# A change to a kernel

A Trainium2 kernel in raw Bass. Each change is traced through the code before it is run; then its result is given, and at the end why.

## The inputs

From the reference program:

~~~python
D_MODEL = 2048
BATCH = 1
SEQ = 256
DEPTH = 2
N_A_LAYERS = DEPTH // 2
N_B_LAYERS = DEPTH - N_A_LAYERS
Q_BLOCK = 128
ROPE_THETA = 10000.0
NORM_EPS = 1e-6
MLA_HEADS = 12
MLA_NOPE_DIM = 128
MLA_ROPE_DIM = 64
MLA_V_DIM = 128
Q_LORA_RANK = 512
KV_LORA_RANK = 512
DIFF_HEADS = 6
DIFF_HEAD_DIM = 128
DIFF_V_DIM = 2 * DIFF_HEAD_DIM
MEM_TOKENS = 256
MEM_HEADS = 4
MEM_HEAD_DIM = 128
D_FF = 5632
CONV_WIDTH = 3
A_IN_WIDTH = Q_LORA_RANK + KV_LORA_RANK + MLA_ROPE_DIM + MEM_HEADS * MEM_HEAD_DIM
B_IN_WIDTH = DIFF_HEADS * 2 * DIFF_HEAD_DIM + MEM_HEADS * MEM_HEAD_DIM
A_OUT_WIDTH = MLA_HEADS * MLA_V_DIM + MEM_HEADS * MEM_HEAD_DIM
B_OUT_WIDTH = DIFF_HEADS * DIFF_V_DIM + MEM_HEADS * MEM_HEAD_DIM
SHARED_KV_WIDTH = DIFF_HEADS * (2 * DIFF_HEAD_DIM + DIFF_V_DIM)
kernel_name = 'hybrid_mla_diffattn_yoco_convffn'
~~~

The reference program's inputs, by name, type and shape:

~~~text
x: float32 [1, 256, 2048]
mem: float32 [1, 256, 2048]
positions: int32 [1, 256]
a_attn_norm_pre: float32 [1, 2048]
a_w_in: float32 [1, 2048, 1600]
a_q_norm: float32 [1, 512]
a_w_uq: float32 [1, 512, 2304]
a_kv_norm: float32 [1, 512]
a_w_ukv: float32 [1, 512, 3072]
a_mem_norm: float32 [1, 2048]
a_w_mem_kv: float32 [1, 2048, 1024]
a_w_o: float32 [1, 2048, 2048]
a_attn_norm_post: float32 [1, 2048]
shared_kv_norm: float32 [2048]
shared_w_kv: float32 [2048, 3072]
b_attn_norm_pre: float32 [1, 2048]
b_w_in: float32 [1, 2048, 2048]
b_lambda_q1: float32 [1, 128]
b_lambda_k1: float32 [1, 128]
b_lambda_q2: float32 [1, 128]
b_lambda_k2: float32 [1, 128]
b_subln: float32 [1, 256]
b_mem_norm: float32 [1, 2048]
b_w_mem_kv: float32 [1, 2048, 1024]
b_w_o: float32 [1, 2048, 2048]
b_attn_norm_post: float32 [1, 2048]
ffn_norm_pre: float32 [2, 2048]
ffn_w_in: float32 [2, 2048, 11264]
ffn_conv_w: float32 [2, 3, 11264]
ffn_conv_b: float32 [2, 11264]
ffn_w_out: float32 [2, 5632, 2048]
ffn_norm_post: float32 [2, 2048]
~~~

## The kernel

This version passes the check below. Parts that the changes do not touch are left out, as marked.

~~~python
import math
from contextlib import ExitStack
import numpy as np
import concourse.bass as bass
from concourse import mybir
P = 128
F32 = mybir.dt.float32
F32R = mybir.dt.float32r
BF16 = mybir.dt.bfloat16
I32 = mybir.dt.int32
ALU = mybir.AluOpType
ACT = mybir.ActivationFunctionType
AX = mybir.AxisListType.X
S = 256
M = 256
TT = S // P
D = 2048
KC = D // P
AH, NOPE, RD = 12, 128, 64
LORA = 512
BH, HD, VD = 6, 128, 256
MH = 4
# ... lines 23 to 30 left out
R = 4
OUT_PIECES = (((0, 1024), (1024, 1536), (1536, 2048)),
              ((0, 512), (512, 1024), (1024, 1536), (1536, 2048)))
HOLD = R
AHEAD = 3
# ... lines 36 to 46 stand in the diff
        entries.append(("plain", tile, k, len(raws)))
        raws.append((tile, k, "entry", len(entries) - 1))
    def unit(half, p):
        r = len(raws)
        entries.extend((kind, 2 * half, p, r) for kind in ("left", "corner", "odd", "even"))
# ... lines 52 to 92 stand in the diff
UNITS = 2 * PAIRS
MEMA, MEMA_T = 0, 0
MEMB, MEMB_T = MEMA + 2 * DSTEPS, MEMA_T + 2
# ... lines 96 to 104 left out
SKV, SKV_T = OUT0 + OSTEPS, OUT0_T + 4
# ... lines 106 to 135 left out
KV_HEADS = 4
# ... lines 137 to 148 left out
def groups_before(phase, kind=None):
# ... lines 150 to 158 left out
def raw_no(s):
    if s < OUT0:
        return s
    if s < SKV:
        return OUT0 + OUT_ENTRIES[s - OUT0][3]
    if s < OUT1:
        return s - EXTRA
    return OUT1 - EXTRA + OUT_ENTRIES[s - OUT1][3]
# ... lines 167 to 172 left out
def val(const, per, i):
    return const if i is None else i * per + const
def program(nc, x_in, mem_in, positions, inv_freq, w, vec, out):
    with ExitStack() as ctx:
        sem = lambda name: ctx.enter_context(nc.semaphore(name))
        base = 16512
        def at(name, shape, dt, offset):
            return nc.alloc_sbuf_tensor_at(name, shape, dt, offset=base + offset)
        KB = 1024
        X0, XT0, RING0, KVB0, H0, M0 = 0, 16 * KB, 48 * KB, 96 * KB, 104 * KB, 192 * KB
        x = at("x", [P, TT, D], F32, X0)
        xT = at("xT", [P, 2, KC, S], F32R, XT0)
        xT_hi, xT_lo = xT[:, 0], xT[:, 1]
        w_raw = at("w_raw", [P, R, 1024], F32, RING0)
        w_hi = at("w_hi", [P, R, 1024], F32R, RING0 + 16 * KB)
        w_lo = at("w_lo", [P, R, 1024], F32R, RING0 + 32 * KB)
        w_sum = at("w_sum", [P, R, 1024], F32, RING0 + 32 * KB)
# ... lines 190 to 198 stand in the diff
        gain_f = at("gain_f", [P, D], F32, XT0 + 16 * KB)
        kmT_b = at("kmT_b", [P, MH, M], F32, KVB0)
        vm_b = at("vm_b", [P, 2, MH, P], F32, KVB0 + 4 * KB)
        mT_hi = at("mT_hi", [P, KC, M], F32R, H0)
        mT_lo = at("mT_lo", [P, KC, M], F32R, H0 + 16 * KB)
# ... lines 204 to 245 left out
        late_sum = at("late_sum", [P, 2, 512], F32, H0 + 52 * KB)
# ... lines 247 to 252 left out
        scratch = at("scratch", [P, 2, 4, S], F32, M0)
# ... lines 254 to 285 left out
        def out_slot(e):
            slot = OUT_SLOTS[e]
# ... lines 288 to 297 stand in the diff
            raw = w_raw[:, s % R, :].rearrange("p (h k n) -> p k h n", k=2, n=P)[:, kind]
            cols = slice(KV_HEADS * P * kind, KV_HEADS * P * (kind + 1))
            hi, lo = (b[:, s % R, cols].rearrange("p (h n) -> p h n", n=P) for b in (w_hi, w_lo))
            return raw, hi, lo
# ... lines 302 to 309 left out
        ps = ctx.enter_context(nc.psum_tensor("ps", [P, 8, 512], F32))
# ... lines 311 to 374 left out
        h_ready = sem("h_ready")
# ... lines 376 to 378 left out
        s_hi = sem("s_hi")
        s_lo = sem("s_lo")
        odd_sums = sem("odd_sums")
        even_sum = sem("even_sum")
        unit_sums = sem("unit_sums")
        fold_copied = sem("fold_copied")
# ... lines 385 to 390 stand in the diff
            ITEMS_A += [("mem", m)] + [("mla", 3 * m + k) for k in range(3)]
        T0_B = len(ITEMS_A)
# ... lines 393 to 400 left out
        def _(sp):
            def load(s, src, per=0, i=None, width=1024):
                if s >= R:
                    sp.wait_ge(lo_ready, val(s - R + 1, per, i))
# ... lines 405 to 407 left out
            def tile(s0, name, steps, n0, per=0, i=None, width=512, first=0):
                cols = slice(n0, n0 + width) if i is None else bass.ds(n0, width)
# ... lines 410 to 492 left out
        def _(pool):
# ... lines 494 to 502 left out
            def causal_rows(no):
                nc.gpsimd.memset(mask_row[:, :], 0.0).then_inc(mask_zeroed, 1)
                pool.wait_ge(mask_zeroed, no)
# ... lines 506 to 518 left out
            def gain_rows_of(name, dst, step):
                pool.wait_ge(step_used, step)
                pool.dma_start(dst[:, :], vec[name].partition_broadcast(P)).then_inc(gain_landed, 16)
            def x_leaves(pieces):
                pool.wait_ge(x_piece, pieces)
                pool.dma_start(x_kept, x[:, :, :].rearrange("p t n -> p (t n)")).then_inc(x_spilled, 16)
            def x_returns(s_out):
# ... lines 526 to 533 stand in the diff
            x_leaves(PIECES_IN1 + len(LAST_PIECES))
            gain_rows_of("ffn_post1", gain_f, OUT1)
            x_returns(OUT1)
        @blk.tensor
        def _(pe):
            def release(tile_no, per=0, i=None):
                if tile_no >= 2:
                    pe.wait_ge(pair_act, val(tile_no - 1, per, i))
                    pe.wait_ge(pair_dve, val(tile_no - 1, per, i))
            def product(s0, steps, tile_no, xhi, xlo, parts, width=512, chunks=2, per=0, i=None,
                        per_t=0, first_chunk=0, late=(), after=None, hold=0, lead=0, turn_done=None,
                        between=None, free_after=None):
# ... lines 546 to 551 left out
                for k, parts_now in turns:
                    single = k in early or k in held
                    part_no = parts.index(parts_now[0]) if single else None
                    if part_no in (None, 0):
                        pe.wait_ge(lo_ready, val(s0 + k + 1, per, i))
                    for step, part, semaphore, value in late:
                        if k == step and part == part_no:
                            pe.wait_ge(semaphore, value)
                    slot = (s0 + k) % R
                    for c in range(chunks):
# ... lines 562 to 566 left out
                        for mode, bank, o0, on, tok, cols in parts_now:
                            dst = ps[:, bank if bank >= 4 else pair + bank, o0:o0 + on]
                            first = n_ch == 0 and bank not in seen
# ... lines 570 to 602 left out
            def merged_product(s0, tile_no, base, per=0, i=None, per_t=0, late=(), after=None,
                               bank_free=()):
                release(tile_no, per_t, i)
                for k in range(DSTEPS):
                    pe.wait_ge(lo_ready, val(s0 + k + 1, per, i))
                    for step, semaphore, value in late:
                        if k == step:
                            pe.wait_ge(semaphore, value)
                    slot = (s0 + k) % R
                    blocks = [(c, m4, slice(512 * c + P * m4, 512 * c + P * (m4 + 1)))
                              for c in range(2) for m4 in range(4)]
                    end = k == DSTEPS - 1
# ... lines 615 to 734 left out
            def token_row(src, semaphore, no):
                pe.wait_ge(semaphore, no)
# ... lines 737 to 747 left out
            def unrotated_transpose(bank, buffer, rows, raw_no):
                pe.wait_ge(raw_ready, raw_no)
# ... lines 750 to 833 left out
            def mem_output(dst, vm, h, p):
                for k in range(2):
                    mm = nc.tensor.matmul(dst[:, 0:S], vm[:, k, h, :], p[:, 256 * k:256 * k + S],
# ... lines 837 to 842 stand in the diff
                    pe.wait_ge(pair_act, BQ_T + 2 + t // 2)
                    pe.wait_ge(pair_dve, BQ_T + 2 + t // 2)
# ... lines 845 to 920 left out
            def first_mem_product():
                banks, begun = ((0, 1), (2, 3)), set()
                for k in range(KC):
                    slot, g = (MEMA + k) % R, k // 2
# ... lines 925 to 1020 left out
            def out_product(s0, t0, layer, h_done, turn_done=None):
                begun = set()
                def terms(bank, xh, xl, wh, wl):
                    for q, (st, mv) in enumerate(((xh, wh), (xh, wl), (xl, wh))):
                        mm = nc.tensor.matmul(ps[:, bank, :], st, mv,
                                              start=bank not in begun and q == 0, stop=False,
                                              skip_group_check=True)
                    begun.add(bank)
                    return mm
                def plain(e, k, pair, tokens):
                    wh, wl, _ = out_slot(e)
                    for c in range(2):
                        cols = slice(512 * c, 512 * (c + 1))
                        for t in tokens:
# ... lines 1035 to 1066 stand in the diff
                                pe.wait_ge(pair_act, t0)
                                pe.wait_ge(pair_dve, t0)
                                pe.wait_ge(s_lo, (PAIRS // 2) * (layer + 1))
# ... lines 1070 to 1078 stand in the diff
                    held = range(last - (HOLD if half else 0), last)
                    for e in range(OUT_ENDS[2 * half], held.start):
                        pe.wait_ge(lo_ready, s0 + e + 1)
                        plain(e, OUT_ENTRIES[e][2], 0, range(TT)).then_inc(step_used, 1)
                    for t in range(TT):
                        for e in held:
                            if t == 0:
                                pe.wait_ge(lo_ready, s0 + e + 1)
                            mm = plain(e, OUT_ENTRIES[e][2], 0, [t])
# ... lines 1088 to 1094 left out
            def ffn_in(s_in, t_in, pieces, rstd_no):
# ... lines 1096 to 1114 left out
                def between(k):
# ... lines 1116 to 1140 left out
            def last_ffn_in(s_in, t_in, rstd_no):
# ... lines 1142 to 1146 left out
                def both_halves(k, banks_now, tok=every):
                    slot = (s_in + k) % R
# ... lines 1149 to 1157 left out
                def high_half(k, banks_now):
                    slot = (s_in + k) % R
# ... lines 1160 to 1231 left out
            def skv_first_tile():
                release(SKV_T)
                pair, started = 2 * (SKV_T % 2), set()
                def terms(k, t, x_part, w_part):
                    slot = (SKV + k) % R
                    for c in range(2):
                        mm = nc.tensor.matmul(ps[:, pair + t, :], x_part[:, 2 * k + c, tok_t[t]],
                                              w_part[:, slot, 512 * c:512 * (c + 1)],
                                              start=t not in started, stop=False,
                                              skip_group_check=True)
                        started.add(t)
                    return mm
# ... lines 1244 to 1258 left out
                for k in range(LEAD):
# ... lines 1260 to 1267 left out
                    terms(k, 1, xbT_lo, w_hi).then_inc(step_used, 1)
# ... lines 1269 to 1368 left out
            pe.wait_ge(e_ready, T0_B + BH + MH)
# ... lines 1370 to 1374 left out
        def _(act):
# ... lines 1376 to 1397 left out
            def split(s, per=0, i=None):
# ... lines 1399 to 1404 left out
                act.wait_ge(w_landed[s % R], val(16 * (raw_no(s) // R + 1), 16 * per // R, i))
                if s >= R:
                    act.wait_ge(step_used, val(s - R + 1, per, i))
# ... lines 1408 to 1413 left out
                if i is None and s < QLAT:
                    row = mem_gain_row(s)
                    for c in kept_kinds(s):
                        raw, hi, _ = kv_columns(s, c)
# ... lines 1418 to 1422 left out
                if i is None and UKV <= s < OA:
                    for c in range(2):
                        raw, hi, _ = kv_columns(s, c)
# ... lines 1426 to 1428 left out
                if i is None and gain_in_split(s):
                    for c in range(2):
                        cols, row = slice(512 * c, 512 * (c + 1)), gain_row(s, c)
# ... lines 1432 to 1477 left out
            def mem_hi(g):
                count["tr"] += 1
                act.wait_ge(tr_ready, count["tr"])
                nc.scalar.activation(mT_hi[:, 2 * g:2 * g + 2, :].rearrange("p c m -> p (c m)"),
                                     ps[:, 4 + g % 4, :], ACT.Copy).then_inc(tr_hi, 1)
# ... lines 1483 to 1500 left out
            def key_copies(j, banks, s_end):
                act.wait_ge(step_used, s_end)
                for c in range(2):
                    h0 = KV_HEADS * j + 2 * c
                    nc.scalar.activation(kT_a[:, h0:h0 + 2, :].rearrange("p h s -> p (h s)"),
                                         ps[:, banks[c], :], ACT.Copy).then_inc(pair_act, 1)
# ... lines 1507 to 1543 left out
            def to_turn(dst, src):
                return nc.scalar.activation(dst, src, ACT.Copy).then_inc(raw_ready, 1)
# ... lines 1546 to 1561 left out
            nc.scalar.activation(qmT_a[:, 0:2, :].rearrange("p h s -> p (h s)"),
                                 ps[:, 2 * (QMEM_T % 2), :], ACT.Copy).then_inc(pair_act, 1)
# ... lines 1564 to 1566 left out
            nc.scalar.activation(kp[:, 0, :], ps[:, 6, 0:S], ACT.Copy).then_inc(tr_copied, 1)
            def rotary_hi(j):
                count["tr"] += 1
                act.wait_ge(tr_ready, count["tr"])
                for n in range(KV_HEADS):
                    rows, cols = slice(RD * (n % 2), RD * (n % 2 + 1)), slice(S * (n // 2), S * (n // 2 + 1))
# ... lines 1573 to 1575 left out
            for j in range(AH // KV_HEADS):
# ... lines 1577 to 1581 left out
                for c in range(2):
                    h0 = KV_HEADS * j + 2 * c
                    nc.scalar.activation(qnT[:, h0:h0 + 2, :].rearrange("p h s -> p (h s)"),
                                         ps[:, (2, 0, 2)[j] + c, :], ACT.Copy).then_inc(pair_act, 1)
# ... lines 1586 to 1677 left out
            def late_high_halves():
                act.wait_ge(late_landed, 16 * LATE)
                for c in range(LATE):
                    a = nc.scalar.activation(late_hi[:, c, :], late_raw[:, c, :], ACT.Copy,
                                             scale=gcol[:, late_row(c):late_row(c) + 1])
                a.then_inc(late_split, 1)
            def late_copy(u, bank):
                act.wait_ge(late_done, u + 1)
                nc.scalar.activation(late_sum[:, u, :], ps[:, bank, :], ACT.Copy,
                                     scale=rstd_m[:, u:u + 1]).then_inc(late_out, 1)
# ... lines 1688 to 1694 stand in the diff
                    load_table(ACT.Sqrt)
                for j in range(3):
# ... lines 1697 to 1731 left out
            def square_x(t, half, pieces):
                if t == 0:
                    act.wait_ge(x_piece, pieces)
                cols = slice(1024 * half, 1024 * (half + 1))
# ... lines 1736 to 1761 left out
            def hand_over_to_last_ffn(last_tile, s_in, gain):
                def hi(g, t=None):
# ... lines 1764 to 1799 left out
            def hand_over_to_skv(last_tile):
                def hi(g, t=None):
# ... lines 1802 to 1829 left out
            def ffn_epilogues(layer, s_in, t_in, g_count):
                splits_to(s_in + CUT)
                def correction(i, j):
                    act.wait_ge(step_used, val(s_in + (j + 1) * DSTEPS, 2 * DSTEPS, i))
                    nc.scalar.activation((u_gate, u_value)[j][:, :, :],
                                         ps[:, 4 * j:4 * j + 4, S:2 * S], ACT.Copy).then_inc(pair_act, 1)
                def first_tap(i, j):
                    act.wait_ge(u_ready, val(2 * g_count + j + 1, 2, i))
                    for m4 in range(4):
                        ch = i * 4 + (m4 + j * FC)
                        a = nc.scalar.activation(
                            scratch[:, j, m4, :], (u_gate, u_value)[j][:, m4, :],
                            ACT.Identity, scale=conv[:, layer, 2, bass.ds(ch, 1)],
                            bias=conv[:, layer, 3, bass.ds(ch, 1)])
                    a.then_inc(tap_ready, 1)
                def gate(i):
                    act.wait_ge(pair_dve, val(t_in + 1, 2, i))
                    nc.scalar.activation(scratch[:, 0], scratch[:, 0],
                                         ACT.Gelu_apprx_tanh).then_inc(gate_ready, 1)
                def hi_half(i):
                    act.wait_ge(h_ready, val(g_count + 1, 1, i))
                    nc.scalar.activation(hT_hi[:, bass.ds(i * 4, 4), :], scratch[:, 1],
# ... lines 1852 to 1860 stand in the diff
                        for j in range(2):
                            for k in range(DSTEPS):
                                split(s_in + j * DSTEPS + k + CUT, 2 * DSTEPS, i)
                                ahead = k + CUT + 1 - DSTEPS
                                if ahead == 3:
                                    correction(i, j)
                                if ahead == 4:
                                    first_tap(i, j)
                                if ahead == 7 and j == 0:
# ... lines 1870 to 1876 stand in the diff
            hand_over_to_ffn(last_tile, IN0, GAIN_ROWS["ffn_pre"], PIECES_IN0, 2 * (IN0_T % 2))
            ffn_epilogues(0, IN0, IN0_T, 0)
# ... lines 1879 to 1937 left out
            nc.scalar.activation(qmT_b[:, 0:2, :].rearrange("p h s -> p (h s)"),
                                 ps[:, 2 * ((BQ_T + 3) % 2), :], ACT.Copy).then_inc(pair_act, 1)
# ... lines 1940 to 1969 left out
        def _(dve):
            linked = [0]
            def link(ins, base=0):
                linked[0] += 1
                ins.then_inc(dve_link, 1)
                dve.wait_ge(dve_link, base + linked[0])
            n_split = [0]
            count = {"N": 0, "sq": 0, "std": 0, "gain": 0, "bank": 0}
            def out_split(s):
                s0, e, units = out_entry(s)
                kind, _, p, r = OUT_ENTRIES[e]
                hi, lo, sums_now = out_slot(e)
# ... lines 1982 to 1988 stand in the diff
                    nc.vector.tensor_tensor(lo, w_raw[:, r % R, :], hi.bitcast(F32), ALU.subtract)\
                        .then_inc(lo_ready, 1)
                else:
# ... lines 1992 to 2012 stand in the diff
                    out_split(s)
                    return
                if i is not None or s >= CHUNKED:
                    dve.wait_ge(hi_ready, val(s + 1, per, i))
                if i is None and UQ <= s < UKV:
                    for rotary in (False, True):
                        d = nc.vector.tensor_tensor(
                            uq_columns(w_lo, s, rotary, True), uq_columns(w_raw, s, rotary, False),
                            uq_columns(w_hi, s, rotary, True).bitcast(F32), ALU.subtract)
                    d.then_inc(lo_ready, 1)
                    return
                if i is None and s < QLAT:
                    row = mem_gain_row(s)
                    for c in kept_kinds(s):
                        if s < CHUNKED:
                            dve.wait_ge((chunk_hi, hi_ready)[c], s + 1)
                        raw, hi, lo = kv_columns(s, c)
# ... lines 2030 to 2036 left out
                if i is None and UKV <= s < OA:
                    for c in range(2):
                        raw, hi, lo = kv_columns(s, c)
# ... lines 2040 to 2042 left out
                if i is None and gain_in_split(s):
                    for c in range(2):
                        cols, row = slice(512 * c, 512 * (c + 1)), gain_row(s, c)
# ... lines 2046 to 2125 left out
            def mem_lo(g):
# ... lines 2127 to 2129 left out
                nc.vector.tensor_tensor(mT_lo[:, ch, :].rearrange("p c m -> p (c m)"),
                                        ps[:, 4 + g % 4, :],
                                        mT_hi[:, ch, :].rearrange("p c m -> p (c m)").bitcast(F32),
                                        ALU.subtract).then_inc(tr_lo, 1)
            for g in range(DSTEPS):
                mem_lo(g)
                if g == 4:
                    dve.wait_ge(mem_landed[len(MEM_PIECES) - 1], 16)
                    for t in range(2):
                        nc.vector.tensor_tensor_reduce(
                            out=squared[:, 1024 * t:1024 * (t + 1)], in0=mem[:, t, 1024:2048],
                            in1=mem[:, t, 1024:2048], scale=1.0, scalar=0.0, op0=ALU.mult,
                            op1=ALU.add, accum_out=ssp[:, t, 1:2]).then_inc(sq_dve, 1)
# ... lines 2143 to 2155 left out
            def mem_keys(kT, base, s_end):
                dve.wait_ge(step_used, s_end)
                for c in range(2):
                    nc.vector.tensor_tensor(kT[:, 2 * c:2 * c + 2, :],
                                            ps[:, base + c, :].rearrange("p (h m) -> p h m", h=2),
                                            rstd_row[:, :].unsqueeze(1).to_broadcast([P, 2, M]),
                                            ALU.mult).then_inc(pair_dve, 1)
# ... lines 2163 to 2228 left out
            def latent_epilogue(k, t, s_end):
                dve.wait_ge(step_used, s_end)
                nc.vector.tensor_scalar(lat[:, k, 1, :], ps[:, 2 * (t % 2) + 1, :], rstd[:, 1:2], None,
                                        ALU.mult).then_inc(pair_dve, 1)
# ... lines 2233 to 2257 left out
            nc.vector.tensor_tensor(kp[:, 1, :], ps[:, 6, 0:S], kp[:, 0, :].bitcast(F32),
                                    ALU.subtract).then_inc(rope_lo, 1)
            def rotary_lo(j):
                dve.wait_ge(tr_copied, rotary_no + j + 1)
                for n in range(KV_HEADS):
                    h, cols = KV_HEADS * j + n, slice(S * (n // 2), S * (n // 2 + 1))
# ... lines 2264 to 2285 left out
            def maxima(t, kind, bank, scale, p):
                m4 = stat[:, t % 4, :]
                if kind == "mem":
                    link(nc.vector.reduce_max(
                        m4[:, 0:2], ps[:, bank(t, 0), :].rearrange("p (q n) -> p q n", q=2), axis=AX))
                    nc.vector.scalar_tensor_tensor(
                        out=m4[:, 0:2], in0=m4[:, 0:2], scalar=-1.0, in1=rstd_mem[:, :],
                        op0=ALU.mult, op1=ALU.mult).then_inc(max_ready, 1)
# ... lines 2294 to 2388 left out
            def late_low_halves():
                dve.wait_ge(late_split, 1)
                for c in range(LATE):
                    d = nc.vector.scalar_tensor_tensor(
                        out=late_lo[:, c, :], in0=late_raw[:, c, :],
                        scalar=gcol[:, late_row(c):late_row(c) + 1],
                        in1=late_hi[:, c, :].bitcast(F32), op0=ALU.mult, op1=ALU.subtract)
                d.then_inc(late_ready, 1)
# ... lines 2397 to 2408 stand in the diff
                nc.vector.tensor_tensor(ps[:, 2:4, :], ps[:, 2:4, :], fold_kept, ALU.add)\
                    .then_inc(folded, 1)
            def wide_epilogue(s0, t0, ends, y, gain, second=None, folds=None):
                count["gain"] += 1
                for j in range(3):
# ... lines 2414 to 2419 left out
                    if j == 2:
                        link(nc.vector.reduce_sum(ssp[:, :, 4], ssp[:, :, 0:3], axis=AX))
                        nc.vector.tensor_scalar(ssp[:, :, 5], ssp[:, :, 4], 1.0 / D, EPS, ALU.mult,
                                                ALU.add).then_inc(part_ready, 1)
                    pr, cols = 2 * ((t0 + j) % 2), slice(512 * j, 512 * (j + 1))
# ... lines 2425 to 2441 left out
                def piece(t, a, z):
                    cols = slice(a, z)
                    nc.vector.scalar_tensor_tensor(
                        out=x[:, t, cols], in0=y[:, t, cols], scalar=nrm[:, 4 + t:5 + t],
                        in1=x[:, t, cols], op0=ALU.mult, op1=ALU.add).then_inc(x_piece, 1)
# ... lines 2447 to 2450 left out
            def x_statistics(no, reach=0):
# ... lines 2452 to 2458 left out
                dve.wait_ge(rstd_ready, no)
# ... lines 2460 to 2488 left out
            def hand_over_to_last_ffn(stage, s_in, t_in, gain, no, copies):
                piece, last_tile = stage
                p = LAST_PIECES
                def lo(g, t=None):
# ... lines 2493 to 2531 left out
            def hand_over_to_skv(stage):
                piece, last_tile = stage
                p = SKV_PIECES
                def lo(g, t=None):
# ... lines 2536 to 2575 left out
            def ffn_epilogues(layer, s_in, t_in, g_count):
                before = linked[0]
                def corrected(i, j, links):
                    dve.wait_ge(pair_act, val(t_in + j + 1, 2, i))
# ... lines 2580 to 2582 left out
                    nc.vector.tensor_tensor(u[:, :, :], u[:, :, :],
                                            rstd_row[:, :].unsqueeze(1).to_broadcast([P, 4, S]),
                                            ALU.mult).then_inc(u_ready, 1)
                def other_taps(i, j, links):
                    dve.wait_ge(tap_ready, val(2 * g_count + j + 1, 2, i))
                    for shift in (1, 2):
                        for m4 in range(4):
                            ch = i * 4 + (m4 + j * FC)
                            u = (u_gate, u_value)[j][:, m4, 0:S - shift]
                            c = scratch[:, j, m4, shift:S]
                            d = nc.vector.scalar_tensor_tensor(
                                out=c, in0=u, scalar=conv[:, layer, 2 - shift, bass.ds(ch, 1)],
                                in1=c, op0=ALU.mult, op1=ALU.add)
# ... lines 2596 to 2606 stand in the diff
                    nc.vector.tensor_tensor(hT_lo[:, hs, :], scratch[:, 1], hT_hi[:, hs, :].bitcast(F32),
# ... lines 2608 to 2629 stand in the diff
                            for k in range(DSTEPS):
                                split(s_in + j * DSTEPS + k + CUT, 2 * DSTEPS, i)
                                ahead = k + CUT + 1 - DSTEPS
                                if ahead == 3:
                                    corrected(i, j, links)
# ... lines 2635 to 2650 stand in the diff
                n_split[0] = s_in + 2 * FJ * DSTEPS + CUT
            stage = wide_epilogue(OA, OA_T, tile_ends, y_o, gain_o, late_low_halves)
            hand_over_to_ffn(stage, IN0, IN0_T, GAIN_ROWS["ffn_pre"], 2,
                             groups_before(T_FFN0, "C"))
# ... lines 2655 to 2661 stand in the diff
                splits_to(SKV + (j + 1) * DSTEPS + AHEAD + (1 if j == 0 else 0))
                dve.wait_ge(pair_act, SKV_T + j + 1)
                pr = 2 * ((SKV_T + j) % 2)
                for t in range(TT):
                    nc.vector.tensor_scalar(v_b[:, t, j, :], ps[:, pr + t, 256:512],
                                            rstd[:, t:t + 1], None, ALU.mult)
# ... lines 2668 to 2801 left out
~~~

## The check

Each version is built for the chip and then run in the instruction-level simulator with its race detector on. The run must end, and the outputs must be finite and agree with the reference within bounds. A version can fail by a data race, a semaphore race, a deadlock, NaN or inf, wrong values, a read of memory that it has not written, or a refusal by the build. The simulator fills memory that was never written with NaN and refuses most reads of bytes that still belong to an earlier tile.

## Change 1, to the kernel above

~~~diff
--- before.py
+++ after.py
@@ -36,11 +36,13 @@
 CUT = 9
 LATE = 2
 LEAD = R
-PAIRS = 4
+PAIRS = 8
 DSTEPS = KC // 2
 LSTEPS = LORA // P // 2
 FSTEPS = FC // 2
 FJ = F // 512
+LEADS = (CUT, 5)
+REST, TAIL = 3, 4
 def out_order():
     entries, raws = [], []
     def plain(tile, k):
@@ -52,41 +54,43 @@
         for tile in (2 * half, 2 * half + 1):
             raws.append((tile, p, "unit", half * PAIRS + p))
     ends, unit_ends, unit_starts = [], [], []
+    ks = range(PAIRS, FSTEPS)
     for half in range(2):
-        ks = list(range(PAIRS, FSTEPS))
-        for k in ks[:CUT]:
-            plain(2 * half, k)
-        rest = ks[CUT:]
+        first, second = ([(2 * half + j, k) for k in ks] for j in range(2))
+        between = first[LEADS[half]:-REST] + second[:-TAIL]
+        for step in first[:LEADS[half]]:
+            plain(*step)
         unit_starts.append(len(entries))
         for p in range(PAIRS):
             unit(half, p)
-            if p == PAIRS - 1:
-                unit_ends.append(len(entries))
-            n = 2 if p < PAIRS - 1 else len(rest)
-            for k in rest[:n]:
-                plain(2 * half, k)
-            rest = rest[n:]
+            gaps = PAIRS - 1
+            for step in between[len(between) * p // gaps:len(between) * (p + 1) // gaps]:
+                plain(*step)
+        unit_ends.append(len(entries))
+        for step in first[-REST:]:
+            plain(*step)
         ends.append(len(entries))
-        for k in ks:
-            plain(2 * half + 1, k)
+        for step in second[-TAIL:]:
+            plain(*step)
         ends.append(len(entries))
     return entries, raws, ends, unit_starts, unit_ends
 OUT_ENTRIES, OUT_RAWS, OUT_ENDS, UNIT_STARTS, UNIT_ENDS = out_order()
 OSTEPS = len(OUT_ENTRIES)
 EXTRA = OSTEPS - len(OUT_RAWS)
-WIDE = 40
+WIDE = 100
 def out_slots():
     slots, users, last = [], [], {k: k - R for k in range(R)}
     last[R] = -1
     for e in range(OSTEPS):
         slot = e % R
-        for e0 in UNIT_STARTS:
-            if e0 <= e < e0 + WIDE:
-                slot = ((e0 + (e - e0) % (R + 1)) % R) if (e - e0) % (R + 1) < R else R
+        turn = e - UNIT_STARTS[0]
+        if 0 <= turn < WIDE:
+            turn = turn % (R + 1)
+            slot = (UNIT_STARTS[0] + turn - 1) % R if turn else R
         slots.append(slot)
         users.append(last[slot])
         last[slot] = e
-    assert all(slots[e] == e % R for e in list(range(CUT)) + list(range(OSTEPS - R + 1, OSTEPS)))
+    assert all(slots[e] == e % R for e in list(range(CUT)) + list(range(OSTEPS - R, OSTEPS)))
     assert EXTRA % R == 0 and OSTEPS % R == 0
     return slots, users
 OUT_SLOTS, OUT_USERS = out_slots()
@@ -190,9 +194,13 @@
         w5_hi = at("w5_hi", [P, 1024], F32R, XT0 + 24 * KB)
         w5_lo = at("w5_lo", [P, 1024], F32R, XT0 + 28 * KB)
         w5_sum = at("w5_sum", [P, 1024], F32, XT0 + 28 * KB)
-        raw_flat = w_raw[:, :, :].rearrange("p r n -> p (r n)")
-        sx_hi = at("sx_hi", [P, PAIRS // 2, 1024], F32R, X0)
-        sx_lo = at("sx_lo", [P, PAIRS // 2, 1024], F32R, X0 + 8 * KB)
+        raw_blocks = w_raw[:, :, :].rearrange("p r (a n) -> p (r a) n", a=2)
+        s32_hi = at("s32_hi", [P, PAIRS // 2, 512], F32R, X0)
+        s32_lo = at("s32_lo", [P, PAIRS // 2, 512], F32R, X0 + 8 * KB)
+        s4_hi = at("s4_hi", [P, PAIRS // 2, 256], F32R, KVB0)
+        s4_lo = at("s4_lo", [P, PAIRS // 2, 256], F32R, KVB0 + 4 * KB)
+        kv_b = at("kv_b", [P, 2048], F32, KVB0)
+        kv_kept = nc.dram_tensor("kv_kept", (P, 2048), F32, kind="Internal").ap()
         x_kept = nc.dram_tensor("x_kept", (P, TT * D), F32, kind="Internal").ap()
         y_f = at("y_f", [P, TT, D], F32, XT0)
         fold_kept, fold_now = y_f[:, :, 1536:2048], y_f[:, :, 1024:1536]
@@ -288,10 +296,14 @@
             if slot == R:
                 return w5_hi[:, :], w5_lo[:, :], w5_sum[:, :]
             return w_hi[:, slot], w_lo[:, slot], w_sum[:, slot]
-        def unit_quarters(r):
-            a = 1024 * (r % R)
-            assert r % R < R - 1
-            return raw_flat[:, a:a + 2048].rearrange("p (q n) -> p q n", q=4)
+        def unit_blocks(r):
+            left, right = 2 * (r % R), 2 * ((r + 1) % R)
+            outer = slice(left, left + 4, 3) if left < right else slice(right + 1, left + 1, 5)
+            return (raw_blocks[:, outer, :], raw_blocks[:, left + 1], raw_blocks[:, right],
+                    raw_blocks[:, right + 1])
+        def odd_columns(r):
+            low, high = slice(0, 512), slice(512, 1024)
+            return (low, high) if r % R < R - 1 else (high, low)
         def mem_gain_row(s):
             return GAIN_ROWS["a_mem" if s < MEMB else "b_mem"] + (s - MEMA) % KC
         def kv_columns(s, kind):
@@ -385,6 +397,9 @@
         folded = sem("folded")
         x_spilled = sem("x_spilled")
         x_back = sem("x_back")
+        kv_summed = sem("kv_summed")
+        kv_spilled = sem("kv_spilled")
+        kv_back = sem("kv_back")
         ostd_ready = sem("ostd_ready")
         ITEMS_A = []
         for m in range(MH):
@@ -526,8 +541,11 @@
                 pool.wait_ge(step_used, s_out + UNIT_ENDS[1])
                 pool.dma_start(x[:, :, :].rearrange("p t n -> p (t n)"), x_kept).then_inc(x_back, 16)
             x_leaves(PIECES_IN0 + len(FFN_PIECES))
+            pool.wait_ge(kv_summed, 1)
+            pool.dma_start(kv_kept, kv_b[:, :]).then_inc(kv_spilled, 16)
             gain_rows_of("ffn_post0", gain_f, OUT0)
             x_returns(OUT0)
+            pool.dma_start(kv_b[:, :], kv_kept).then_inc(kv_back, 16)
             pool.wait_ge(step_used, SKV)
             causal_rows(2)
             gain_rows_of("b_post", gain_ob, OB)
@@ -837,6 +855,8 @@
                                           start=k == 0, stop=k == 1)
                 return mm
             def scores_b(t):
+                if t == BH:
+                    pe.wait_ge(kv_back, 16)
                 if t in (1, 3, 4, 8, 9):
                     pe.wait_ge(e_ready, T0_B + (t - 1 if t >= 8 else t))
                 if t in (0, 2):
@@ -1035,32 +1055,33 @@
                             mm = terms(pair + t, hT_hi[:, 2 * k + c, tok_t[t]],
                                        hT_lo[:, 2 * k + c, tok_t[t]], wh[:, cols], wl[:, cols])
                     return mm
-                def unit(e, kind, p):
+                def unit(e, kind, p, r):
                     wh, wl, _ = out_slot(e)
                     a, b = slice(0, 512), slice(512, 1024)
                     def h(c, t, cols, bank):
                         return terms(bank, hT_hi[:, 2 * p + c, tok_t[t]],
                                      hT_lo[:, 2 * p + c, tok_t[t]], wh[:, cols], wl[:, cols])
-                    def s(form, cols, bank):
-                        o = 256 * form + P * (p % 2)
-                        return terms(bank, sx_hi[:, p // 2, o:o + P], sx_lo[:, p // 2, o:o + P],
+                    def s(hi, lo, o, cols, bank):
+                        o += P * (p % 2)
+                        return terms(bank, hi[:, p // 2, o:o + P], lo[:, p // 2, o:o + P],
                                      wh[:, cols], wl[:, cols])
                     if kind == "left":
                         h(0, 0, a, 4)
                         return h(1, 0, b, 2)
                     if kind == "corner":
-                        return s(3, a, 0)
+                        return s(s4_hi, s4_lo, 0, a, 0)
                     if kind == "odd":
-                        s(0, a, 1)
-                        return s(1, b, 6)
-                    s(2, a, 5)
+                        t1, t3 = odd_columns(r)
+                        h(0, 1, t1, 7)
+                        return s(s32_hi, s32_lo, 0, t3, 6)
+                    s(s32_hi, s32_lo, 256, a, 5)
                     return h(1, 1, b, 3)
                 for half in range(2):
                     release(t0 + 2 * half)
                     begun.clear()
                     first = OUT_ENDS[2 * half - 1] if half else 0
                     for e in range(first, OUT_ENDS[2 * half]):
-                        kind, j, k, _ = OUT_ENTRIES[e]
+                        kind, j, k, r = OUT_ENTRIES[e]
                         if e == UNIT_STARTS[half]:
                             release(t0 + 2 * half + 1)
                             if half == 0:
@@ -1070,9 +1091,10 @@
                             else:
                                 pe.wait_ge(folded, 4 * layer + 2)
                         pe.wait_ge(lo_ready, s0 + e + 1)
-                        if half == 0 and k == FSTEPS - 2:
+                        if half == 0 and (j, k) == (0, FSTEPS - 2):
                             pe.wait_ge(h_lo, h_done)
-                        mm = plain(e, k, 2, range(TT)) if kind == "plain" else unit(e, kind, k)
+                        mm = plain(e, k, 2 - 2 * (j % 2), range(TT)) if kind == "plain" else \
+                            unit(e, kind, k, r)
                         mm.then_inc(step_used, 1)
                     pe.wait_ge(folded, 4 * layer + 2 * half + 1)
                     last = OUT_ENDS[2 * half + 1]
@@ -1688,7 +1710,6 @@
             def fold_copies(s0, half):
                 splits_to(s0 + UNIT_ENDS[half] + 4)
                 act.wait_ge(step_used, s0 + UNIT_ENDS[half])
-                nc.scalar.activation(fold_now[:, 0], ps[:, 1, :], ACT.Copy)
                 nc.scalar.activation(fold_kept[:, 0], ps[:, 4, :], ACT.Copy).then_inc(fold_copied, 1)
             def wide_epilogue(s0, t0, ends, second=None, folds=None):
                 if s0 != OA:
@@ -1852,9 +1873,11 @@
                                          ACT.Copy).then_inc(h_hi, 1)
                 def sums_hi(i):
                     act.wait_ge(s_sums, val(layer * (PAIRS // 2) + 1, 1, i))
-                    nc.scalar.activation(sx_hi[:, bass.ds(i, 1), :].rearrange("p a n -> p (a n)"),
-                                         scratch[:, 0].rearrange("p a b -> p (a b)"), ACT.Copy)\
-                        .then_inc(s_hi, 1)
+                    forms = scratch[:, 0].rearrange("p a b -> p (a b)")
+                    at_i = lambda b: b[:, bass.ds(i, 1), :].rearrange("p a n -> p (a n)")
+                    nc.scalar.activation(at_i(s32_hi), forms[:, 0:512], ACT.Copy)
+                    nc.scalar.activation(at_i(s4_hi), forms[:, 512:768], ACT.Copy).then_inc(s_hi, 1)
+                act.wait_ge(kv_spilled, 16)
                 act.wait_ge(x_spilled, 16 * (layer + 1))
                 for first, end in ((0, PAIRS // 2), (PAIRS // 2, FJ)):
                     with act.Fori(first, end) as i:
@@ -1870,7 +1893,7 @@
                                     gate(i)
                                 if ahead == 7 and j == 1:
                                     hi_half(i)
-                                if ahead == 9 and j == 1 and first == 0:
+                                if ahead == 8 and j == 1 and first == 0:
                                     sums_hi(i)
                 n_split[0] = s_in + 2 * FJ * DSTEPS + CUT
             last_tile = wide_epilogue(OA, OA_T, tile_ends, late_high_halves)
@@ -1982,7 +2005,7 @@
                 unit_no = units + UNITS // 2 * (e >= OUT_ENDS[1]) + p + 1
                 dve.wait_ge(hi_ready, s + 1)
                 if kind == "corner":
-                    nc.vector.tensor_tensor(lo[:, 0:512], unit_quarters(r)[:, 3],
+                    nc.vector.tensor_tensor(lo[:, 0:512], unit_blocks(r)[3],
                                             hi[:, 0:512].bitcast(F32), ALU.subtract)\
                         .then_inc(lo_ready, 1)
                 elif kind in ("plain", "left"):
@@ -1992,21 +2015,23 @@
                     nc.vector.tensor_tensor(lo, sums_now, hi.bitcast(F32), ALU.subtract)\
                         .then_inc(lo_ready, 1)
                 if kind == "left":
-                    quarters, no = unit_quarters(r), raw_no(s0) + r + 1
+                    outer, _, b12, _ = unit_blocks(r)
+                    no = raw_no(s0) + r + 1
                     dve.wait_ge(w_landed[no % R], 16 * (no // R + 1))
                     dve.wait_ge(step_used, s0 + OUT_USERS[e + 2] + 1)
                     nc.vector.tensor_tensor(
-                        out_slot(e + 2)[2].rearrange("p (a n) -> p a n", a=2), quarters[:, 0:4:3, :],
-                        quarters[:, 2].unsqueeze(1).to_broadcast([P, 2, 512]), ALU.add)\
+                        out_slot(e + 2)[2].rearrange("p (a n) -> p a n", a=2), outer,
+                        b12.unsqueeze(1).to_broadcast([P, 2, 512]), ALU.add)\
                         .then_inc(odd_sums, 1)
                 if kind == "corner":
-                    quarters, odd, even = unit_quarters(r), out_slot(e + 1)[2], out_slot(e + 2)[2]
+                    _, b21, _, b22 = unit_blocks(r)
+                    odd, even = out_slot(e + 1)[2], out_slot(e + 2)[2]
                     dve.wait_ge(step_used, s0 + OUT_USERS[e + 2] + 1)
                     dve.wait_ge(odd_sums, unit_no)
-                    nc.vector.tensor_tensor(even[:, 0:512], odd[:, 0:512], quarters[:, 3], ALU.add)\
+                    nc.vector.tensor_tensor(even[:, 0:512], odd[:, odd_columns(r)[0]], b22, ALU.add)\
                         .then_inc(even_sum, 1)
                     dve.wait_ge(even_sum, unit_no)
-                    nc.vector.tensor_tensor(even[:, 512:1024], even[:, 0:512], quarters[:, 1],
+                    nc.vector.tensor_tensor(even[:, 512:1024], even[:, 0:512], b21,
                                             ALU.add).then_inc(unit_sums, 1)
             def split(s, per=0, i=None):
                 if i is None and out_entry(s):
@@ -2397,12 +2422,12 @@
             def fold(s0, folds, half):
                 splits_to(s0 + UNIT_ENDS[half] + 4)
                 dve.wait_ge(fold_copied, folds // 2 + 1)
-                p1, u3, q5, u2 = (fold_kept[:, 0], fold_kept[:, 1], fold_now[:, 0], fold_now[:, 1])
-                nc.vector.tensor_tensor(ps[:, 0, :], ps[:, 0, :], q5, ALU.add)
+                p1, u3, u2 = fold_kept[:, 0], fold_kept[:, 1], fold_now[:, 0]
                 link(nc.vector.tensor_tensor(u2, ps[:, 5, :], p1, ALU.add))
-                nc.vector.tensor_tensor(ps[:, 0, :], ps[:, 0, :], u2, ALU.subtract)
                 link(nc.vector.tensor_tensor(u3, ps[:, 6, :], u2, ALU.add))
-                nc.vector.tensor_tensor(ps[:, 1, :], ps[:, 1, :], u3, ALU.subtract)\
+                nc.vector.tensor_tensor(fold_now[:, 0], ps[:, 7, :], u2, ALU.subtract)
+                link(nc.vector.tensor_tensor(fold_now[:, 1], ps[:, 7, :], u3, ALU.subtract))
+                nc.vector.tensor_tensor(ps[:, 0:2, :], ps[:, 0:2, :], fold_now, ALU.add)\
                     .then_inc(folded, 1)
                 splits_to(s0 + OUT_ENDS[2 * half] + AHEAD)
                 dve.wait_ge(step_used, s0 + OUT_ENDS[2 * half])
@@ -2596,11 +2621,18 @@
                         if shift == 1:
                             link(d, i * links)
                     d.then_inc(pair_dve, 1)
-                def gate_times_value(i):
+                def gate_times_value(i, links):
                     dve.wait_ge(pair_dve, val(t_in + 2, 2, i))
                     dve.wait_ge(gate_ready, val(g_count + 1, 1, i))
-                    nc.vector.tensor_tensor(scratch[:, 1], scratch[:, 0], scratch[:, 1], ALU.mult)\
-                        .then_inc(h_ready, 1)
+                    d = nc.vector.tensor_tensor(scratch[:, 1], scratch[:, 0], scratch[:, 1], ALU.mult)
+                    if links == 4:
+                        d.then_inc(h_ready, 1)
+                        return
+                    link(d, i * links)
+                    link(nc.vector.tensor_tensor(forms[:, 0], blocks[:, :, 0, 0, :],
+                                                 blocks[:, :, 0, 1, :], ALU.subtract), i * links)
+                    nc.vector.tensor_tensor(blocks[:, :, 0, 1, :], blocks[:, :, 0, 1, :],
+                                            blocks[:, :, 1, 1, :], ALU.subtract).then_inc(h_ready, 1)
                 def lo_half(i):
                     dve.wait_ge(h_hi, val(g_count + 1, 1, i))
                     hs = bass.ds(i * 4, 4)
@@ -2608,22 +2640,21 @@
                                             ALU.subtract).then_inc(h_lo, 1)
                 forms = scratch[:, 0].rearrange("p a (b n) -> p a b n", b=2)
                 blocks = scratch[:, 1].rearrange("p (b c) (t n) -> p b c t n", c=2, t=TT)
-                def odd_forms(i):
-                    nc.vector.tensor_tensor(forms[:, 0], blocks[:, :, 0, 1, :], blocks[:, :, 1, 1, :],
-                                            ALU.subtract)
-                    link(nc.vector.tensor_tensor(forms[:, 1], blocks[:, :, 0, 0, :],
-                                                 blocks[:, :, 0, 1, :], ALU.subtract), i * 6)
-                def even_forms(i):
-                    link(nc.vector.tensor_tensor(forms[:, 2], forms[:, 0], blocks[:, :, 0, 0, :],
-                                                 ALU.subtract), i * 6)
-                    nc.vector.tensor_tensor(forms[:, 3], forms[:, 2], blocks[:, :, 1, 0, :],
+                def even_forms(i, links):
+                    dve.wait_ge(h_ready, val(g_count + 1, 1, i))
+                    link(nc.vector.tensor_tensor(forms[:, 1], blocks[:, :, 0, 1, :],
+                                                 blocks[:, :, 0, 0, :], ALU.subtract), i * links)
+                    nc.vector.tensor_tensor(forms[:, 2], forms[:, 1], blocks[:, :, 1, 0, :],
                                             ALU.add).then_inc(s_sums, 1)
                 def forms_lo(i):
                     dve.wait_ge(s_hi, val(layer * (PAIRS // 2) + 1, 1, i))
+                    flat = scratch[:, 0].rearrange("p a b -> p (a b)")
                     at_i = lambda b: b[:, bass.ds(i, 1), :].rearrange("p a n -> p (a n)")
-                    nc.vector.tensor_tensor(at_i(sx_lo), scratch[:, 0].rearrange("p a b -> p (a b)"),
-                                            at_i(sx_hi).bitcast(F32), ALU.subtract).then_inc(s_lo, 1)
-                for first, end, links in ((0, PAIRS // 2, 6), (PAIRS // 2, FJ, 4)):
+                    nc.vector.tensor_tensor(at_i(s32_lo), flat[:, 0:512], at_i(s32_hi).bitcast(F32),
+                                            ALU.subtract)
+                    nc.vector.tensor_tensor(at_i(s4_lo), flat[:, 512:768], at_i(s4_hi).bitcast(F32),
+                                            ALU.subtract).then_inc(s_lo, 1)
+                for first, end, links in ((0, PAIRS // 2, 7), (PAIRS // 2, FJ, 4)):
                     linked[0] = before - links * first
                     with dve.Fori(first, end) as i:
                         for j in range(2):
@@ -2635,16 +2666,13 @@
                                 if ahead == 5:
                                     other_taps(i, j, links)
                                 if ahead == 6 and j == 1:
-                                    gate_times_value(i)
+                                    gate_times_value(i, links)
                                 if ahead == 7 and j == 1:
+                                    if first == 0:
+                                        even_forms(i, links)
                                     lo_half(i)
-                                if j == 1 and first == 0:
-                                    if ahead == 7:
-                                        odd_forms(i)
-                                    if ahead == 8:
-                                        even_forms(i)
-                                    if ahead == 9:
-                                        forms_lo(i)
+                                if ahead == 9 and j == 1 and first == 0:
+                                    forms_lo(i)
                     assert linked[0] - before + links * first == links
                     before += links * (end - first)
                     linked[0] = before
@@ -2655,7 +2683,8 @@
             dve.wait_ge(late_out, 2)
             for u in range(2):
                 vm = vm_b[:, u, :, :].rearrange("p h n -> p (h n)")
-                nc.vector.tensor_tensor(vm, late_sum[:, u, :], vm, ALU.add)
+                d = nc.vector.tensor_tensor(vm, late_sum[:, u, :], vm, ALU.add)
+            d.then_inc(kv_summed, 1)
             ffn_epilogues(0, IN0, IN0_T, 0)
             hand_over_to_skv(wide_epilogue(OUT0, OUT0_T, OUT_ENDS, y_f, gain_f, folds=0))
             for j in range(BH):
~~~

### Trace

1. The hunks in order.
 - Constants: `PAIRS` goes to 8, `LEADS`, `REST` and `TAIL` are new. `out_order` interleaves both tiles of a half. `WIDE` goes to 100 with one slot window.
 - SBUF: `s32_*` at X0, `s4_*` and `kv_b` at KVB0, DRAM `kv_kept`.
 - `unit_blocks` and `odd_columns` replace `unit_quarters`.
 - Semaphores `kv_summed`, `kv_spilled`, `kv_back`. Pool spills and restores `kv_b`; PE waits in `scores_b`.
 - PE unit: new operands, bank 7 in use. Plain steps choose pair 2 or 0.
 - ACT: one fold copy gone, `sums_hi` split in two and moved to ahead 8, a wait on `kv_spilled`.
 - DVE: unit sums, fold, `gate_times_value`, forms, links 6 to 7, `kv_summed`.

2. Entry counts. F is 5632, so FSTEPS = 22, FJ = 11, and `ks` is 8..21, 14 steps. Half 0: 9 leads, `between` = 2 + 10 = 12, 32 unit entries, 3 rest, 4 tail = 60. Half 1: 5 leads, 6 + 10 = 16, 32, 3, 4 = 60. For p = 7 the slice starts at `len(between)`, so it is empty, and nothing is lost. UNIT_STARTS = 9, 65; UNIT_ENDS = 53, 113; OUT_ENDS = 56, 60, 116, 120. Raws are 2·(28+16) = 88, EXTRA = 32. Both modulo asserts hold.

3. Slots. e = 9 gets slot 4 (user -1), 10 gets 1 (user 5), 11 gets 2 (user 6), 12 gets 3 (user 7), 13 gets 0 (user 8), 14 gets 4 again. The window ends at e = 108, turn 99, slot 0; e = 109 gets 109%4 = 1, user 105. Entries 0..8 and 116..119 sit at e%4, so the assert passes, and SKV can take the ring as `s % R`. `w5` occupies XT0+24..32 KB, `y_f` 0..16 KB, `gain_f` 16..24 KB: no overlap. Its first writer needs step_used s0, after the xT readers.

4. Can the split waits lock? "left" waits for `OUT_USERS[e + 2]`, which is e-3 in the window; "corner" waits for the user of the even slot, two entries before left. Last unit, 109..112, has R slots: odd 111 uses slot 3, user 107; even 112 uses slot 0, user 108. DVE at corner 110 waits for step 108, already split. Unit 6 is 102..105, slots 3, 0, 4, 1, odd user 99, even user 100. Every wait points back.

5. Raw blocks. First unit r = 9: left block 2, right block 4, outer = slice(2,6,3) = 2, 5 = B11, B22. With r%4 = 3: left 6, right 0, outer = slice(1,7,5) = 1, 6 = B22, B11; `odd_columns` swaps, so t1 is still B11+B12. For r%4 = 2 the slice(4,8,3) gives 4, 7, in range. The ACT side of the unit split is left out; whether it named `unit_quarters` cannot be read here.

6. Algebra. `gate_times_value` stores A11-A21 in form 0, then turns block (c0,t1) into A21-A22. Form 1 = A21-A22-A11, form 2 = form 1 + A12. Even low = B11+B12+B22, even high = that + B21. The products are:
 - bank 4: P1 = A11·B11; bank 2: A12·B21
 - bank 7: (A21-A22)(B11+B12)
 - bank 6: (A11-A21)(B22+B12)
 - bank 5: form 1·(B11+B12+B22)
 - bank 3: A22·(all four); bank 0: form 2·B22.

 Fold: u2 = P5+P1, u3 = P6+u2. Bank 3 + u3: the A11 terms cancel, A21 leaves B11, A22 leaves B21. Bank 0 + P7 - u2: A11·B12 + A12·B22. Bank 1 + P7 - u3: A21·B12 + A22·B22. Bank 2 + P1 is right. The altered block in hT is read only by `h(0, 1, t1, 7)`; plain steps read k ≥ 8, and only `first == 0` iterations (i 0..3, pairs 0..7) alter it.

7. Fold ordering. The second `fold_now` write and the final add follow links. `fold_now[:, 0]` holds u2; its overwrite comes after the linked u3 reader, and a later link wait stands before the add reads it. That relies on DVE finishing in order; the Trainium skill's ScalarE/VectorE queues are strict FIFO (PSUM page), and an intervening op removes the stale read (vector page). `ps[:, 0:2]` is one PSUM input against one SBUF input, legal, fp32. Meanwhile PE runs e = 53..55 on banks 2 and 3 only, and waits for `folded` before the tail on 0 and 1. ACT alone reads bank 4, ordered by `fold_copied`. Half 1 units wait `folded` 4·layer+2, so banks 4..7 are free. Half 0's bank 7 was last read by FFN corrections, covered by pair_act and pair_dve at t0.

8. Accumulation starts. `begun` clears per half, and banks 0 and 1 start only after `release(t0 + 2 * half + 1)` at the unit start; leads touch 2 and 3 only. Bank 1 is begun by a tile-1 plain step, before the fold reads it. The tail adds with bits set.

9. Lock around the half change: `splits_to(57)` needs split 56, slot user 51, before step 53. For half 1, 117 needs entry 116, user 112. The epilogue splits to 119 need user 114. Held entries 116..119 match OUT_ENDS[2]. Half 1's unit at 65 waits for tile 1's epilogue, while DVE may be only at entry 63; that epilogue needs steps below 60 only. No circle.

10. hT readiness: `(j, k) == (0, 20)` is e = 54, before any tile-1 step with k ≥ 18. Pairs 18, 19 come from i = 9, whose `lo_half` precedes the i = 10 pair_dve that `release(t0)` covers.

11. Forms in time. DVE ahead 6: product, link, form 0, link, in-place block, h_ready. Ahead 7: `even_forms` waits its own h_ready, link between forms 1 and 2, s_sums, then `lo_half`. ACT ahead 7 `hi_half`, ahead 8 `sums_hi`; DVE ahead 9 `forms_lo`. Neither waits on a later thing of the other. Link count: 6 held two form links, so 4 remain; plus 2 and 1 gives 7, matching the assert. With links = 4 the early return increments h_ready once. Next trip's `first_tap` overwrites scratch 0 only after u_ready, behind `forms_lo`. Offsets: forms are 256 wide, so 0:512 and 512:768 match `s`'s 0 and 256 and s4's 0, with i = p//2. s_lo reaches 4·(layer+1).

12. Spill. kv_b is 8 KB over kmT_b and vm_b, ending at H0; s4 fits in it. `kv_summed` comes with the last vm add; late_copy is not in the printed `ffn_epilogues`, and DVE already needs `late_out` 2 before its own, so ACT's wait on `kv_spilled` is not seen closing a loop; the call line is left out. Does the restore read `kv_kept` early, with no wait on `kv_spilled` in Pool? ACT waited for it before writing s4_hi, then s_hi, s_lo, PE, and Pool waits step_used UNIT_ENDS[1] in `x_returns`. Ordered. The same chain frees s4. PE's first memory-head read waits `kv_back` 16 at t == BH; the item order is left out, though BH heads followed by MH fits `T0_B + BH + MH`. In layer 1, s4 writes come long after those reads through step_used.

13. x region: s32 fills X0..X0+16 KB, written after `x_spilled` 16·(layer+1), and x returns after the last unit. Closed.

14. Weighing: no fault was met. The riskiest new access is Pool's restore into `kv_b` over s4, closed by `pool.wait_ge(step_used, s_out + UNIT_ENDS[1])` and, for the reader, `pe.wait_ge(kv_back, 16)`. What remains is the unseen ACT unit split, loader and late_copy place. The forecast is a pass.

Verdict before the run: it passes the check (chance of passing: 80 in 100).

### Result

The version read memory that it had not written, or went out of bounds.

~~~text
RuntimeError: Attempt to read data for sbuf tensor kv_b_62 (id: 19) accessed memory that's potentially conflicting with
  - kmT_b_65 (line 184, 
~~~

## Trying a fix

The message, cut after `(line 184, `, refuses a read through `kv_b_62` of bytes that conflict with `kmT_b_65`. `kv_b` and `kmT_b` both start at `KVB0`, and `vm_b` lies at `KVB0 + 4 * KB`. `mem_keys` writes its `kT` argument, likely `kmT_b` here, and the last sums write `vm_b`. After `kv_summed`, Pool's added `pool.dma_start(kv_kept, kv_b[:, :])` reads all 8 KB under a third name, which never wrote them. The wait orders the bytes but does not make them the alias's own. The restore has the same slip reversed: it writes `kv_b`, and PE then likely reads the two tensors under their own names. Each half must leave and return through its own tensor, with both DMAs counted. Mending the spill alone would leave the restore at fault. The DRAM tensor `kv_kept` can stay.

~~~diff
--- before.py
+++ after.py
@@ -200,5 +200,4 @@
         s4_hi = at("s4_hi", [P, PAIRS // 2, 256], F32R, KVB0)
         s4_lo = at("s4_lo", [P, PAIRS // 2, 256], F32R, KVB0 + 4 * KB)
-        kv_b = at("kv_b", [P, 2048], F32, KVB0)
         kv_kept = nc.dram_tensor("kv_kept", (P, 2048), F32, kind="Internal").ap()
         x_kept = nc.dram_tensor("x_kept", (P, TT * D), F32, kind="Internal").ap()
@@ -543,8 +542,12 @@
             x_leaves(PIECES_IN0 + len(FFN_PIECES))
             pool.wait_ge(kv_summed, 1)
-            pool.dma_start(kv_kept, kv_b[:, :]).then_inc(kv_spilled, 16)
+            kv_parts = (kmT_b[:, :, :].rearrange("p h m -> p (h m)"),
+                        vm_b[:, :, :, :].rearrange("p k h n -> p (k h n)"))
+            for c, part in enumerate(kv_parts):
+                pool.dma_start(kv_kept[:, 1024 * c:1024 * (c + 1)], part).then_inc(kv_spilled, 16)
             gain_rows_of("ffn_post0", gain_f, OUT0)
             x_returns(OUT0)
-            pool.dma_start(kv_b[:, :], kv_kept).then_inc(kv_back, 16)
+            for c, part in enumerate(kv_parts):
+                pool.dma_start(part, kv_kept[:, 1024 * c:1024 * (c + 1)]).then_inc(kv_back, 16)
             pool.wait_ge(step_used, SKV)
             causal_rows(2)
@@ -857,5 +860,5 @@
             def scores_b(t):
                 if t == BH:
-                    pe.wait_ge(kv_back, 16)
+                    pe.wait_ge(kv_back, 32)
                 if t in (1, 3, 4, 8, 9):
                     pe.wait_ge(e_ready, T0_B + (t - 1 if t >= 8 else t))
@@ -1878,5 +1881,5 @@
                     nc.scalar.activation(at_i(s32_hi), forms[:, 0:512], ACT.Copy)
                     nc.scalar.activation(at_i(s4_hi), forms[:, 512:768], ACT.Copy).then_inc(s_hi, 1)
-                act.wait_ge(kv_spilled, 16)
+                act.wait_ge(kv_spilled, 32)
                 act.wait_ge(x_spilled, 16 * (layer + 1))
                 for first, end in ((0, PAIRS // 2), (PAIRS // 2, FJ)):
~~~

Both tensors hold 1024 floats per partition, so the two DMAs fill and restore the 2048 columns exactly. The bytes are read under the names that wrote them. ACT and PE wait for 32, the full counts, before overwriting or reading. No SBUF is added. The chief risk lies in what the early stop hid: the new order of units, the left-out ACT split and the item order at `t == BH`. A pass is somewhat more likely than not. Chance of passing: 66 in 100.

The patched version passed the check.

The pass confirms that the build and the simulator accept each half spilled and restored through `kmT_b` and `vm_b`; the patched version was not run on a chip. The same data moves between the same addresses, so the patch quiets an ownership check and repairs no order of events. Each single DMA becomes two. That "Mending the spill alone would leave the restore at fault" is unproven: no run tested it, and PE's reads rest on left-out lines.

## Why change 1 failed

The deciding rule is one of ownership: the simulator counts a written byte as belonging to the tensor it was written through, and refuses most reads of that byte under another name, a DMA's source read here among them. It comes from the message and from the check's statement. Before the change, the printed lines neither moved the memory keys and values in `kmT_b` and `vm_b` nor read them under a second name.

The code puts the same data at the same addresses, and `kv_summed` orders the spill behind the vector writes. On that evidence only the checker objects. No chip run shows this.

The trace in hindsight. Step 12 went wrong. It says "kv_b is 8 KB over kmT_b and vm_b, ending at H0", which is the deciding fact, and then tests only size and order. It did not ask whether bytes written under two names may be read under a third.

The check's own text says the simulator "refuses most reads of bytes that still belong to an earlier tile". The printed lines that place `kmT_b`, `vm_b` and `kv_b`, with no printed writer of `kv_b` before the spill, would have shown the refusal. The restore raised the same question in reverse.

Step 14 repeated the miss: it ranked the restore as riskiest and closed it by semaphores alone, which say nothing about ownership.

The recounted entries, slots, users, link total and algebra in steps 2 to 6 and 9 to 11 hold, and the patched version keeps them unchanged.

To carry over. When a change adds a new tensor over existing bytes to move them by DMA, find who wrote those bytes under that exact name before the first read, and under which name the restored bytes are read; ordering and size do not answer this in the simulator.
